# A change to a kernel

A Trainium2 kernel in raw Bass. Each change is traced through the code before it is run; then its result is given, and at the end why.

## The inputs

From the reference program:

~~~python
D_MODEL = 2048
BATCH = 1
SEQ = 256
DEPTH = 1
CTX_LEN = 256
GRID_W = 64
N_DIR = 2
MIX_WIDTH = D_MODEL
GLA_HEADS = 4
GLA_WIDTH = MIX_WIDTH // 2
GLA_DV = GLA_WIDTH // GLA_HEADS
GLA_DK = GLA_DV // 2
GLA_LR = 16
GLA_NORMALIZER = 16.0
MLSTM_HEADS = 4
MLSTM_WIDTH = MIX_WIDTH - GLA_WIDTH
MLSTM_DV = MLSTM_WIDTH // MLSTM_HEADS
MLSTM_DK = MLSTM_DV // 2
CHUNK = 64
D_FF = 128 * ((8 * D_MODEL // 3 + 127) // 128)
CONV_K = 3
EPS = 1e-6
PROJ_SIZES = (GLA_HEADS * GLA_DK, GLA_HEADS * GLA_DK, GLA_WIDTH, GLA_WIDTH, GLA_LR,
              MLSTM_HEADS * MLSTM_DK, MLSTM_HEADS * MLSTM_DK, MLSTM_WIDTH, MLSTM_WIDTH,
              N_DIR * 2 * MLSTM_HEADS)
PROJ_WIDTH = sum(PROJ_SIZES)
PROJ_SPLITS = tuple(int(s) for s in np.cumsum(PROJ_SIZES)[:-1])
DEPTH_2 = 2
PLE_DIM = 256
POOL_EXPAND = 2
E_POOL = POOL_EXPAND * D_MODEL
POOL_WINDOWS = (2, 4, 8, 16)
N_POOL_GROUPS = len(POOL_WINDOWS)
G_POOL = E_POOL // N_POOL_GROUPS
N_HEADS = D_MODEL // 128
V_DIM = 128
def setup_inputs(seed=0):
    out = dict(first_inputs(seed))
    for name, value in second_inputs(seed + 1).items():
        if name != "x":
            out[name + "_2"] = value
    return out
def setup_inputs(seed=0):
    import zlib
    import numpy as np
    out = dict(_drawn_inputs(seed))
    spreads = {}
    factors = {'mlstm_g_norm': 3.092,
     'conv_b': 8.0,
     'post_norm_2': 2.855,
     'pool_scale_2': 3.519,
     'mla_q_norm_2': 6.518,
     'mla_kv_norm_2': 4.033,
     'ple_norm_2': 23.098}
    for name, (base, spread) in spreads.items():
        noise = np.random.default_rng([zlib.crc32(name.encode()), seed]).standard_normal(out[name].shape)
        drawn = base * np.exp(spread * noise) if base else spread * noise
        out[name] = __import__('jax').numpy.asarray(drawn.astype(out[name].dtype))
    for name, factor in factors.items():
        out[name] = (out[name] * factor).astype(out[name].dtype)
    return out
~~~

## The kernel

This version passes the check below. Parts that the changes do not touch are left out, as marked.

~~~python
from contextlib import ExitStack
import numpy as np
import concourse.bass as bass
from concourse import mybir
F32 = mybir.dt.float32
F32R = mybir.dt.float32r
I32 = mybir.dt.int32
I8 = mybir.dt.int8
ALU = mybir.AluOpType
ACT = mybir.ActivationFunctionType
AX = mybir.AxisListType.X
P = 128
D = 2048
KD = D // P
T = 256
HEADS = 4
DK, DV = 128, 256
FF = 5504
KF = FF // P
EPS = 1e-6
# ... lines 21 to 23 left out
WINDOWS = (2, 4, 8, 16)
NH = 16
SM_SCALE = (128 + 64) ** -0.5
LEVELS = (128, 64, 32, 16, 8, 4, 2, 1)
BLOCKS = 16
SLOT = BLOCKS * P
RING, PAIR = 4, 2
ROUNDS = (8, 2, 7, 7)
MGROUPS = max(ROUNDS)
# ... lines 33 to 39 stand in the diff
BASE, COUNT, EVAC = {}, {}, {}
_s = _e = 0
for _n, _c, _v in PHASES:
    BASE[_n], COUNT[_n], EVAC[_n] = _s, _c, _e
    _s, _e = _s + _c, _e + _v
SLOTS = _s
MOD_AT = BASE["mix_out"] + 2
def loads_before(s):
    return EARLY if s < MOD_AT else MSLOTS
VEC, _w = {}, 0
# ... lines 50 to 74 stand in the diff
class Steps:
    def __init__(self, eng, sem, base=0):
        self.eng, self.sem, self.base, self.n = eng, sem, base, 0
    def start(self):
        self.eng.wait_ge(self.sem, self.base)
    def done(self, ins):
        ins.then_inc(self.sem, 1)
        self.n += 1
    def wait(self):
        if self.n:
            self.eng.wait_ge(self.sem, self.base + self.n)
def turns(eng, n, tail=0, lead=0):
    q = max((n - tail) // RING, 0)
    if q > lead + 1:
        for j in range(RING * lead):
            yield j // RING, j % RING
        with eng.Fori(lead, q) as i:
            for r in range(RING):
                yield i, r
    else:
        q = 0
    for j in range(RING * q, n):
        yield j // RING, j % RING
def build(nc, A, out):
    with ExitStack() as ctx:
        sems = {}
        def sem(name):
            if name not in sems:
                sems[name] = ctx.enter_context(nc.semaphore(name))
            return sems[name]
        arena0 = (nc.sbuf_base + 63) // 64 * 64
        ctx.enter_context(nc.sbuf_tensor("arena", [P, (nc.sbuf_usable_end - arena0 - 64) // 4], F32))
        def at(name, cols, kb, dt=F32, rows=P):
            return nc.alloc_sbuf_tensor_at(name, [rows, cols], dt, offset=arena0 + int(kb * KB))
        RAW = [at(f"raw{i}", SLOT, 8 * i) for i in range(RING)]
        HI = [at(f"hi{i}", SLOT, 32 + 8 * i, F32R) for i in range(PAIR)]
        LO = [at(f"lo{i}", SLOT, 48 + 8 * i, F32R) for i in range(PAIR)]
        vec = at("vec", NVEC, 64)
        mods = at("mods", 192, 67.5)
        eye = at("eye", P, 68.25)
        ones = at("ones", P, 68.75)
        ssq = at("ssq", T, 69.25)
        rs = at("rs", T, 70.25)
# ... lines 118 to 120 left out
        wk = lambda name, cols, kb, dt=F32, rows=P: at(name, cols, W0 + kb, dt, rows)
# ... lines 122 to 168 left out
        R = wk("R", KD * T, 134)
        tmpx = wk("tmpx", T, 118)
        tn = wk("tn", KD * T, 118)
        x2h, x2l = wk("x2h", KD * T, 86, F32R), wk("x2l", KD * T, 102, F32R)
        hh, hl = wk("hh", KF * T, 0, F32R), wk("hl", KF * T, 43, F32R)
# ... lines 174 to 178 left out
        UPW = 16 + T
        xph, xpl = wk("xph", KD * T, 96, F32R), wk("xpl", KD * T, 112, F32R)
# ... lines 181 to 183 left out
        up = [wk("up0", UPW, 128), wk("up1", UPW, 129.0625)]
        ws = [wk("ws0", UPW, 130.125), wk("ws1", UPW, 131.1875)]
        pf = wk("pf", T, 132.25)
        gt = [wk("gt0", 2 * T, 128), wk("gt1", 2 * T, 130)]
        O = wk("O", KD * T, 0)
        ot = wk("ot", KD * T, 16)
        pj0 = wk("pj0", KD * T, 32)
# ... lines 191 to 197 stand in the diff
        kpr = wk("kpr", 2 * T, 24)
        kp = wk("kp", 2 * T, 26)
        cs = wk("cs", 2 * T, 28)
        sg2 = wk("sg2", 16 * T, 32)
        lath, latl = wk("lath", 8 * T, 48, F32R), wk("latl", 8 * T, 56, F32R)
        ssqk = wk("ssqk", T, 30)
        rsk = wk("rsk", T, 31)
# ... lines 205 to 225 left out
        PS = [ctx.enter_context(nc.psum_tensor(f"ps{i}", [P, 512], F32)) for i in range(8)]
        raw_loaded = [sem(f"raw_loaded{i}") for i in range(RING)]
        hi_ready, lo_ready = sem("hi_ready"), sem("lo_ready")
        mod_used = sem("mod_used")
        slot_used = sem("slot_used")
        evacuated = sem("evacuated")
        def v(name, j=0, n=1):
            return vec[:, bass.ds(VEC[name] + j, n)] if not isinstance(j, int) else \
                vec[:, VEC[name] + j:VEC[name] + j + n]
        def blk(t, j, n=1):
            return t[:, bass.ds(j * T, n * T)] if not isinstance(j, int) else t[:, j * T:(j + n) * T]
# ... lines 237 to 245 left out
        def _(sp):
# ... lines 247 to 252 left out
            def after_split(q, s, r=None):
                sp.wait_ge(lo_ready, 2 * s + 2)
# ... lines 255 to 276 left out
            sp.dma_start(out, R[:, :]).then_inc(sem("stored"), 16)
            sp.wait_ge(sem("stored"), 16)
        @block.scalar
        def _(act):
            def split(phase, i, r, ahead=2):
                t = where(phase, i, r) + ahead
                if isinstance(t, int) and t >= SLOTS:
                    return
                p = BASE[phase] + r + ahead
                if isinstance(i, int):
                    p += RING * i
                    i = 0
                act.wait_ge(raw_loaded[p % RING], 16 * (i + p // RING + 1 + loads_before(p) // RING))
                if not isinstance(t, int) or t >= 2:
                    act.wait_ge(slot_used, t - 1)
                for h in range(2):
                    c = slice(h * SLOT // 2, (h + 1) * SLOT // 2)
                    act.activation(HI[p % PAIR][:, c], RAW[p % RING][:, c], ACT.Copy).then_inc(hi_ready, 1)
            def round_hi(name, dst, src, quads=4, order=lambda q: q):
                for n in range(quads):
# ... lines 297 to 305 stand in the diff
                    if hi:
                        for b in range(4 * q, 4 * q + 4):
                            ins = act.activation(blk(hi, b), blk(src, b), ACT.Copy, scale=v(gain, b))
                        ins.then_inc(sem("operand_hi"), 1)
                    act.activation(blk(dst, 4 * q, 4), blk(src, 4 * q, 4), ACT.Square).then_inc(sem("squares_ready"), 1)
            def mod_rows(n):
                act.wait_ge(mod_used, MSTART[n + 1])
                act.activation(mrows[n][:, :], PS[7][0:16, :], ACT.Copy).then_inc(sem("mod_rows"), 1)
# ... lines 314 to 316 left out
            for dst, name in ((lvl_words, "lvl"), (rep_sel, "rep_sel"), (sel_if, "sel_if"), (w_lr, "w_lr")):
                act.dma_start(dst[:, :], A[name]).then_inc(sem("tables_loaded"), 16)
# ... lines 319 to 321 left out
            for s in range(2):
                act.activation(sq[s][:, :], blk(xf, KD * s, KD), ACT.Square).then_inc(sem("squares_ready"), 1)
# ... lines 324 to 330 left out
            act.wait_ge(slot_used, BASE["lr"] + 1)
            act.activation(zlr[:, :], PS[0][:, :], ACT.Copy).then_inc(evacuated, 1)
            kview = K[:, :].rearrange("p (s b t) -> p s b t", s=2, b=8)
            for half, scale in ((0, 1.0), (1, DK ** -0.5)):
                for r in range(4):
                    b = 4 * half + r
                    split("key", half, r)
                    act.wait_ge(slot_used, BASE["key"] + b + 1)
                    act.activation(kview[:, :, b, :], PS[b % 2][:, :].rearrange("p (s t) -> p s t", s=2),
                                   ACT.Copy, scale=scale).then_inc(evacuated, 1)
            with act.Fori(0, 2) as i:
                for r in range(8):
                    split("value", 2 * i, r)
                    if r % 4 == 3:
                        act.wait_ge(slot_used, BASE["value"] + 8 * i + r + 1)
                        for tt in range(4):
                            act.activation(V[:, bass.ds(i * 1024 + (tt * 2048 + (r // 4) * 512), 512)],
                                           PS[4 * (r // 4) + tt][:, :], ACT.Copy).then_inc(evacuated, 1)
            for half, scale in ((0, DK ** -0.5), (1, 1.0)):
                for r in range(4):
                    b = 4 * half + r
                    split("query", half, r)
                    act.wait_ge(slot_used, BASE["query"] + b + 1)
                    act.activation(blk(Q, b), PS[b % 2][:, 0:T], ACT.Copy, scale=scale).then_inc(evacuated, 1)
# ... lines 355 to 387 left out
            for g in range(2):
                act.wait_ge(sem("gla_sum"), g + 1)
                act.activation(rgrp[:, g * 512:(g + 1) * 512], PS[4 + g][:, :], ACT.Sqrt, bias=v("eps"),
                               scale=1.0 / DV).then_inc(sem("gla_root"), 1)
# ... lines 392 to 409 left out
            act.dma_start(R[:, :], A["xt"][:, 0:KD * T]).then_inc(sem("R_loaded"), 16)
            for n in range(9):
                h, d = n // 2, n % 2
                if n < 8:
# ... lines 414 to 416 left out
                    for t in range(2, 4):
                        c = t * 64 + 32 * d + h
                        act.activation(W[:, t * T:(t + 1) * T], blk(neg_g, 4 * d + h), ACT.Exp,
                                       bias=gtok[:, c:c + 1]).then_inc(sem("w_ctx"), 1)
                    act.wait_ge(sem("w_arg"), n + 1)
                    act.activation(W[:, 0:2 * T], W[:, 0:2 * T], ACT.Exp).then_inc(sem("w_x"), 1)
                if n >= 2 and d == 0:
                    act.wait_ge(sem("ml_h"), h)
                    act.activation(tmpo[:, :], blk(omix, 2 * h - 2, 2), ACT.Square).then_inc(sem("ml_sq"), 1)
                    act.wait_ge(sem("ml_sum"), h)
                    act.activation(rden[(h - 1) % 2][:, :], PS[7][:, 0:T], ACT.Sqrt, bias=v("eps"),
                                   scale=1.0 / DV).then_inc(sem("ml_root"), 1)
# ... lines 429 to 434 left out
            def ff_silu(j, b):
                act.wait_ge(sem("conv"), 9 * j + 9)
                act.activation(sil[b][:, :], acc[b][:, :], ACT.Silu, bias=v("conv_b", j)).then_inc(sem("ff_silu"), 1)
            def ff_hi(j, b):
                act.wait_ge(sem("ff_made"), j + 1)
                act.activation(blk(hh, j), ht[b][:, :], ACT.Copy).then_inc(sem("ff_hi"), 1)
            for i, r in turns(act, 2 * KF, lead=1):
                split("up", i, r)
                j, b = 2 * i + r // 2, r // 2
                first = isinstance(i, int) and i == 0 and r < 2
                if r % 2 == 0:
# ... lines 446 to 449 left out
                    act.wait_ge(slot_used, where("up", i, r) + 1)
                    if not isinstance(i, int) or i:
                        act.wait_ge(sem("ff_silu"), j - 1)
                    act.activation(pad[b][:, :].rearrange("p (y x) -> p y x", x=66)[:, 1:1 + GRID_H, 1:1 + GRID_W],
                                   PS[r][:, 0:T].rearrange("p (y x) -> p y x", x=GRID_W), ACT.Copy).then_inc(sem("pad_ready"), 1)
                    act.activation(acc[b][:, :], PS[r][:, 0:T], ACT.Copy, scale=v("conv_w", 9 * j + 4)).then_inc(sem("gate_used"), 1)
                elif not first:
# ... lines 457 to 468 stand in the diff
                    u = 2 * i + r // 2
                    if r % 2:
                        act.wait_ge(sem("pool_made"), u + 1)
                        act.activation(blk(ph, u), pf[:, :], ACT.Copy).then_inc(sem("pool_hi"), 1)
                        act.wait_ge(evacuated, EVAC["pool_in"] + (4 * i + (r + 1)))
                        act.activation(blk(sg, u), blk(sg, u), ACT.Silu).then_inc(sem("sg_ready"), 1)
            for i, r in turns(act, 16):
                split("group", i, r)
                s = 4 * i + r
                act.wait_ge(evacuated, EVAC["group"] + s + 1)
                act.activation(blk(y2h, 2 * s, 2), gt[r % 2][:, :], ACT.Copy).then_inc(sem("y2_hi"), 1)
            def p_operand(tag, ptr, pth):
                act.dma_start(ptr[:, :], A["pt"][:, tag * 2 * T:(tag + 1) * 2 * T]).then_inc(sem(f"p{tag}_loaded"), 16)
                act.wait_ge(sem(f"p{tag}_loaded"), 16)
                act.activation(pth[:, :], ptr[:, :], ACT.Copy).then_inc(sem(f"p{tag}_hi"), 1)
            def proj(tag, pj, s):
                split(f"proj{tag}", 0, s)
                act.wait_ge(slot_used, BASE[f"proj{tag}"] + s + 1)
                for b in range(4):
                    ins = act.activation(blk(pj, 8 * s + 2 * b, 2), PS[4 + b][:, :], ACT.Copy)
                ins.then_inc(evacuated, 1)
# ... lines 490 to 495 left out
            def gate(tag, tail=0):
                name = f"plegate{tag}"
                for i, r in turns(act, 16, tail, lead=1):
                    u = 4 * i + r
                    split(name, i, r)
                    act.wait_ge(evacuated, EVAC[name] + u + 1)
                    act.activation(sgt[r % 2][:, :], sgt[r % 2][:, :], ACT.Sigmoid).then_inc(sem(f"gate{tag}_ready"), 1)
# ... lines 503 to 506 left out
            def gated_hi(u):
                act.wait_ge(sem("gate0_used"), u + 2)
                act.activation(blk(xmh, u), blk(R, u), ACT.Copy, scale=v("pre1", u)).then_inc(sem("operand_hi"), 1)
            act.wait_ge(slot_used, BASE["pool_out"])
# ... lines 511 to 523 left out
            act.activation(cs[:, 0:T], ang[1][:, :], ACT.Sin, bias=v("halfpi"), scale=-1.0).then_inc(sem("rope_cs"), 1)
# ... lines 525 to 534 left out
            for s in range(6):
# ... lines 536 to 539 left out
                for b in range(2):
                    dst = blk(qn, 4 * s + 2 * b, 2) if s < 4 else blk(qraw, 2 * b, 2)
# ... lines 542 to 556 left out
            for n in range(NH + 3):
                if n < NH:
# ... lines 559 to 561 left out
                    for t, c in ((0, slice(0, P)), (1, slice(P, 3 * P))):
                        act.activation(p_[n % 3][:, c], s_[n % 2][:, c], ACT.Exp, bias=stat[:, 8 * n + t:8 * n + t + 1],
                                       scale=SM_SCALE, accum_out=stat[:, 8 * n + 2 + t:8 * n + 3 + t]).then_inc(sem("p_exp"), 1)
# ... lines 565 to 582 left out
        def _(dve):
            own = Steps(dve, sem("vector_steps"))
            def split(phase, i, r, ahead=2):
                t = where(phase, i, r) + ahead
                if isinstance(t, int) and t >= SLOTS:
                    return
                p = BASE[phase] + r + ahead
                for h in range(2):
                    c = slice(h * SLOT // 2, (h + 1) * SLOT // 2)
                    dve.wait_ge(hi_ready, 2 * t + h + 1)
                    dve.tensor_tensor(LO[p % PAIR][:, c], RAW[p % RING][:, c], HI[p % PAIR][:, c].bitcast(F32),
                                      ALU.subtract).then_inc(lo_ready, 1)
            def recip(name, dst):
                dve.wait_ge(sem("norm_root"), reached("root", name, 1))
                own.done(dve.reciprocal(dst, dst))
                own.wait()
            def rest(name, q, hi, lo, src, at=None):
                dve.wait_ge(sem("operand_hi"), reached("hi", name, q + 1))
                q = q if at is None else at
                dve.tensor_tensor(blk(lo, 4 * q, 4), blk(src, 4 * q, 4), blk(hi, 4 * q, 4).bitcast(F32),
                                  ALU.subtract).then_inc(sem("operand_rest"), 1)
# ... lines 604 to 623 left out
            def gained_rest(name, q, src, gain, hi, lo):
                dve.wait_ge(sem("operand_hi"), reached("hi", name, q + 1))
                for b in range(4 * q, 4 * q + 4):
                    ins = dve.scalar_tensor_tensor(blk(lo, b), blk(src, b), v(gain, b), blk(hi, b).bitcast(F32),
                                                   ALU.mult, ALU.subtract)
                ins.then_inc(sem("operand_rest"), 1)
            def add_squares(name, src, count=4):
                dve.wait_ge(sem("squares_ready"), reached("squares", name, count))
                dve.tensor_reduce(ssq[:, :], src[:, 0:KD * T].rearrange("p (k t) -> p t k", t=T), AX,
                                  ALU.add).then_inc(sem("ssq_ready"), 1)
# ... lines 634 to 646 left out
                                  ALU.add).then_inc(sem("ssq_ready"), 1)
# ... lines 648 to 691 left out
            for n in range(8):
                step = 1 if n < 4 else -1
                for s, dst in ((0, cumx), (1, cumc)):
                    src = loga[:, n * 512 + s * T:n * 512 + (s + 1) * T][:, ::step]
# ... lines 696 to 763 left out
            own.done(dve.tensor_scalar(ri[:, :], PS[5][0:64, :], v("gate_b", 0)[0:64, :], None, ALU.add))
            own.done(dve.tensor_scalar(rf[:, :], PS[6][0:64, :], v("gate_b", 1)[0:64, :], None, ALU.add))
# ... lines 766 to 791 left out
            for n in range(9):
# ... lines 793 to 808 left out
                if n >= 1:
# ... lines 810 to 820 left out
                    t2 = tmpo[:, :].rearrange("p (a t) -> p a t", t=T)
                    n2 = PS[4 + d][:, :].rearrange("p (a t) -> p a t", t=T)
# ... lines 823 to 845 left out
            for i, r in turns(dve, 16):
# ... lines 847 to 849 left out
                dve.scalar_tensor_tensor(blk(R, u), PS[r % 2][:, 0:T], mods[:, bass.ds(64 + 2 * u, 1)], blk(R, u),
                                         ALU.mult, ALU.add).then_inc(evacuated, 1)
                dve.wait_ge(evacuated, EVAC["mix_out"] + u + 1)
                accumulate(Steps(dve, sem("square_steps"), reached("steps", "n2") + 2 * u), blk(R, u), tmpx)
# ... lines 854 to 858 left out
            def ff_product(j, b):
                dve.wait_ge(sem("ff_silu"), j + 1)
                dve.wait_ge(slot_used, BASE["up"] + 2 * j + 2)
                if not isinstance(j, int) or j >= 2:
                    dve.wait_ge(sem("ff_x"), j - 1)
                dve.tensor_tensor(ht[b][:, :], sil[b][:, :], PS[2 * b + 1][:, 0:T], ALU.mult).then_inc(sem("ff_made"), 1)
            def ff_rest(j, b):
                dve.wait_ge(sem("ff_hi"), j + 1)
                dve.tensor_tensor(blk(hl, j), ht[b][:, :], blk(hh, j).bitcast(F32), ALU.subtract).then_inc(sem("ff_x"), 1)
            TAPS = ((accb, 0), (acc, 1), (accb, 2), (acc, 3), (accb, 6), (acc, 5), (accb, 8), (acc, 7))
            def conv(j, b, steps):
                pv = pad[b][:, :].rearrange("p (y x) -> p y x", x=66)
                for n in steps:
                    if n >= 2:
                        dve.wait_ge(sem("conv"), 9 * j + (n if n == 8 else n - 1))
                    if n == 8:
                        dve.tensor_tensor(acc[b][:, :], acc[b][:, :], accb[b][:, :], ALU.add).then_inc(sem("conv"), 1)
                        continue
                    total, t = TAPS[n]
# ... lines 878 to 880 left out
                    ins = dve.tensor_scalar(a3, window, tap, None, ALU.mult) if n == 0 else \
                        dve.scalar_tensor_tensor(a3, window, tap, a3, ALU.mult, ALU.add)
                    ins.then_inc(sem("conv"), 1)
            for i, r in turns(dve, 2 * KF, lead=1):
                split("up", i, r)
                j, b = 2 * i + r // 2, r // 2
                first = isinstance(i, int) and i == 0 and r < 2
                if r % 2 == 0:
                    if not first:
                        ff_product(j - 1, 1 - b)
                    dve.wait_ge(sem("gate_used"), j + 1)
                    if not isinstance(j, int) or j >= 2:
                        dve.wait_ge(sem("conv"), 9 * j - 9)
                    conv(j, b, range(5))
                else:
                    conv(j, b, range(5, 9))
                    if not first:
# ... lines 898 to 927 stand in the diff
                        if r % 2:
                            dve.wait_ge(slot_used, where("pool_in", i, r) + 1)
                            dve.tensor_tensor(blk(sg, u), PS[r][:, 0:T], rs[:, :], ALU.mult).then_inc(evacuated, 1)
                            dve.wait_ge(sem("pool_hi"), u + 1)
                            dve.tensor_tensor(blk(pl, u), pf[:, :], blk(ph, u).bitcast(F32), ALU.subtract).then_inc(sem("pool_x"), 1)
                            continue
                        buf = up[r // 2]
                        st = Steps(dve, sem("window_steps"), 8 * sum(range(2, g + 2)) + (g + 2) * (u - 8 * g))
                        dve.wait_ge(slot_used, where("pool_in", i, r) + 1)
                        dve.wait_ge(sem("pool_x"), u)
                        dve.tensor_tensor(buf[:, 16:UPW], PS[r][:, 0:T], rs[:, :], ALU.mult).then_inc(evacuated, 1)
                        dve.wait_ge(evacuated, EVAC["pool_in"] + (4 * i + (r + 1)))
                        src = buf
                        for l in range(g + 1):
                            dst, lag = ws[l % 2], 1 << l
                            st.done(dve.tensor_tensor(dst[:, 16:UPW], src[:, 16:UPW], src[:, 16 - lag:UPW - lag], ALU.add))
                            st.wait()
                            src = dst
                        st.done(dve.tensor_tensor(src[:, 16:32], src[:, 16:32], v("corr", 16 * g, 16), ALU.mult))
                        st.wait()
                        dve.scalar_tensor_tensor(pf[:, :], src[:, 16:UPW], 1.0 / WINDOWS[g], buf[:, 16:UPW],
                                                 ALU.mult, ALU.subtract).then_inc(sem("pool_made"), 1)
            dve.wait_ge(sem("sg_ready"), 32)
            for i, r in turns(dve, 16):
                split("group", i, r)
                s = 4 * i + r
                dve.wait_ge(slot_used, where("group", i, r) + 1)
# ... lines 955 to 959 left out
                ins.then_inc(evacuated, 1)
                dve.wait_ge(sem("y2_hi"), s + 1)
                dve.tensor_tensor(blk(y2l, 2 * s, 2), gt[r % 2][:, :], blk(y2h, 2 * s, 2).bitcast(F32),
                                  ALU.subtract).then_inc(sem("y2_x"), 1)
            def p_rest(tag, ptr, pth, ptl):
                dve.wait_ge(sem(f"p{tag}_hi"), 1)
                dve.tensor_tensor(ptl[:, :], ptr[:, :], pth[:, :].bitcast(F32), ALU.subtract).then_inc(sem(f"p{tag}_x"), 1)
            def after_block(tag, squares, xh_, xl_):
                split(f"proj{tag}", 0, 0)
                recip(f"post{tag}", rs[:, :])
                for q in range(5):
                    if q < 4:
                        for b in range(4 * q, 4 * q + 4):
                            own.done(dve.scalar_tensor_tensor(blk(O, b), blk(O, b), v(f"post{tag}", b), rs[:, :], ALU.mult, ALU.mult))
                        own.wait()
                        dve.tensor_tensor(blk(R, 4 * q, 4), blk(R, 4 * q, 4), blk(O, 4 * q, 4), ALU.add).then_inc(sem("part_ready"), 1)
# ... lines 976 to 992 left out
                    dve.wait_ge(sem("operand_hi"), reached("hi", "m", 1) + u)
                    dve.scalar_tensor_tensor(blk(xml, u), blk(R, u), v("pre1", u), blk(xmh, u).bitcast(F32),
                                             ALU.mult, ALU.subtract).then_inc(sem("operand_rest"), 1)
# ... lines 996 to 1021 left out
            own.done(dve.tensor_scalar(ang[0][:, :], ang[2][:, :], v("invf"), None, ALU.mult))
# ... lines 1023 to 1047 left out
            for j in range(26):
                split("mla_in", j // 4, j % 4)
                dst = blk(ql, j) if j < 8 else blk(kpr, j - 8) if j < 10 else blk(sg2, j - 10)
# ... lines 1051 to 1065 left out
            dve.wait_ge(sem("operand_rest"), reached("x", "lat", 2))
# ... lines 1067 to 1078 left out
            for n in range(NH + 4):
# ... lines 1080 to 1091 left out
                if 1 <= n <= NH:
# ... lines 1093 to 1096 left out
                    own.wait()
# ... lines 1098 to 1106 left out
                if n >= 4:
                    h = n - 4
                    dve.wait_ge(sem("y3_hi"), h + 1)
                    dve.tensor_tensor(blk(y3l, h), yt[h % 2][:, :], blk(y3h, h).bitcast(F32), ALU.subtract).then_inc(sem("y3_x"), 1)
            clear_ssq()
            p_rest(1, ptr1, pth1, ptl1)
            for i, r in turns(dve, 16):
                split("mla_out", i, r)
                u = 4 * i + r
                dve.wait_ge(evacuated, EVAC["mla_out"] + u + 1)
                accumulate(Steps(dve, sem("square_steps"), reached("steps", "post1") + 2 * u), blk(O, u), tmpq)
# ... lines 1118 to 1120 left out
        def _(pe):
            def mm3(o, wh, wl, ah, al, start, stop, swap=False):
                kw = dict(skip_group_check=True)
                if swap:
                    pe.matmul(o, ah, wh, start=start, stop=False, **kw)
                    pe.matmul(o, ah, wl, start=False, stop=False, **kw)
                    return pe.matmul(o, al, wh, start=False, stop=stop, **kw)
                pe.matmul(o, wh, ah, start=start, stop=False, **kw)
                pe.matmul(o, wh, al, start=False, stop=False, **kw)
                return pe.matmul(o, wl, ah, start=False, stop=stop, **kw)
            def slot(phase, i, r, product, count=BLOCKS):
                s = where(phase, i, r)
                p = (BASE[phase] + r) % PAIR
                for n in range(count):
                    if n % (count // 2) == 0:
                        pe.wait_ge(lo_ready, 2 * s + n // (count // 2) + 1)
                    c = slice(n * SLOT // count, (n + 1) * SLOT // count)
                    ins = product(n, HI[p][:, c], LO[p][:, c])
                ins.then_inc(slot_used, 1)
# ... lines 1140 to 1146 stand in the diff
                    return mm3(PS[bank][:, 0:T], h, l, blk(ah, n), blk(al, n), n == 0, n == 15)
                slot(phase, i, r, product)
            def out_major(phase, i, r, ah, al, operand=None):
                u = 4 * i + r
                if not isinstance(u, int) or EVAC[phase] + u - 1 > 0:
                    pe.wait_ge(evacuated, EVAC[phase] + u - 1)
                out_block(phase, i, r, ah, al, r % 2, operand)
            def sum_squares(name, kind, o=None, src=None):
                done = dict(SHARED[kind])[name]
                pe.wait_ge(sem({"steps": "square_steps", "ssq": "ssq_ready"}[kind]), reached(kind, name, done))
                src = ssq[:, :] if src is None else src
                o = PS[2][:, 0:T] if o is None else o
                pe.matmul(o, ones[:, :], src, start=True, stop=True, skip_group_check=True).then_inc(sem("norm_sum"), 1)
            def add_squares(name, src, o, quads=4):
                per = dict(SHARED["squares"])[name] // quads
                for q in range(quads):
                    pe.wait_ge(sem("squares_ready"), reached("squares", name, per * (q + 1)))
                    for b in range(KD // quads * q, KD // quads * (q + 1)):
                        ins = pe.matmul(o, ones[:, :], blk(src, b), start=b == 0, stop=b == KD - 1, skip_group_check=True)
                ins.then_inc(sem("norm_sum"), 1)
            def mod_block(u, n, place, g, start=False, stop=False):
                k = 4 * (u % 4) + n
                lo = k * MW + 2 * (MGROUPS - 1 - g)
                ins = pe.matmul(PS[7][0:16, :], cwin[:, lo:lo + 16], RAW[place][:, n * 512:(n + 1) * 512], start=start, stop=stop,
                                skip_group_check=True)
# ... lines 1172 to 1179 left out
            def fill(count):
                for _ in range(count):
# ... lines 1182 to 1185 left out
                    if n == 0:
                        pe.wait_ge(raw_loaded[q % RING], 16 * (q // RING + 1))
# ... lines 1188 to 1191 left out
            pe.wait_ge(sem("ssq_ready"), reached("ssq", "n1", 2))
            pe.wait_ge(sem("ones_ready"), 1)
            pe.matmul(PS[2][:, :], ones[:, :], ssqx[:, :], start=True, stop=True).then_inc(sem("norm_sum"), 1)
# ... lines 1195 to 1204 left out
                        pe.wait_ge(sem("operand_rest"), reached("x", "x1", n // 2 + 2))
# ... lines 1206 to 1244 left out
            for d in range(2):
# ... lines 1246 to 1255 left out
                for g in range(2):
                    if d:
                        pe.wait_ge(sem("state_ready"), 2)
                    for h in (2 * g, 2 * g + 1):
                        for t in range(2):
                            ins = pe.matmul(PS[2 + g][:, (h % 2) * DV:(h % 2 + 1) * DV], kend_t[:, t * 512 + h * P:t * 512 + (h + 1) * P],
                                            V[:, (2 + t) * 2048 + h * DV:(2 + t) * 2048 + (h + 1) * DV], start=t == 0, stop=t == 1,
                                            skip_group_check=True)
# ... lines 1264 to 1266 left out
            for n in range(2 * NL):
# ... lines 1268 to 1277 left out
                for a in range(4 if l == 0 else 8):
# ... lines 1279 to 1284 left out
                    ins = pe.matmul(o, qk[n % 2][:, ck:ck + P], qk[n % 2][:, cq:cq + P], start=True, stop=True,
                                    skip_group_check=True)
# ... lines 1287 to 1350 left out
            for n in range(9):
                h, d = n // 2, n % 2
                if n < 8:
# ... lines 1354 to 1359 left out
                    for a in range(3):
                        if a == 2 and n:
                            pe.wait_ge(sem("ml_taken"), n)
                        for t in range(4):
# ... lines 1364 to 1366 left out
                            ins = pe.matmul(o, w, W[:, t * T:(t + 1) * T], start=t == 0, stop=t == 3, skip_group_check=True)
                    ins.then_inc(sem("ml_done"), 1)
                if n >= 2 and d == 0:
# ... lines 1370 to 1374 left out
                    for a in range(2):
                        ins = pe.matmul(PS[7][:, 0:T], ones[:, :], tmpo[:, a * T:(a + 1) * T], start=a == 0, stop=a == 1)
                    ins.then_inc(sem("ml_sum"), 1)
            for i, r in turns(pe, 16, lead=1):
                out_major("mix_out", i, r, yh, yl, "y")
            sum_squares("n2", "steps")
            for i, r in turns(pe, 2 * KF, lead=1):
# ... lines 1382 to 1391 stand in the diff
                        PS[n // 2][:, (n % 2) * T:(n % 2 + 1) * T], h, l, blk(ah, u), blk(al, u), first and n % 2 == 0, False))
                for r in range(4):
                    one(0, r, r, first=r == 0)
                n = COUNT[phase] // 4
                with pe.Fori(1, n) as i:
                    for r in range(4):
# ... lines 1398 to 1411 stand in the diff
                pe.wait_ge(evacuated, EVAC["group"] + u - 1)
                slot("group", i, r, lambda n, h, l: mm3(
                    PS[r % 2][:, (n // 8) * T:(n // 8 + 1) * T], h, l, blk(ph, 8 * i + n % 8), blk(pl, 8 * i + n % 8),
                    n % 8 == 0, n % 8 == 7))
            pe.wait_ge(sem("y2_x"), 16)
            k_major("pool_out", y2h, y2l)
            def proj(tag, pth, ptl, s):
                if s:
                    pe.wait_ge(evacuated, EVAC[f"proj{tag}"] + 1)
                slot(f"proj{tag}", 0, s, lambda n, h, l: mm3(
                    PS[4 + n // 4][:, (n // 2 % 2) * T:(n // 2 % 2 + 1) * T], h, l, blk(pth, n % 2), blk(ptl, n % 2),
                    n % 2 == 0, n % 2 == 1))
            def gate(tag, gh, gl, tail=0):
                for i, r in turns(pe, 16, tail, lead=1):
# ... lines 1426 to 1442 left out
            pe.wait_ge(sem("operand_rest"), reached("x", "lat", 2))
            pe.wait_ge(evacuated, EVAC["uq"])
            for name, n_slots, first in (("uq", 6, 0), ("uk", 4, 4)):
                for s in range(n_slots):
                    e = EVAC[name] + (s - 1)
                    pe.wait_ge(evacuated, e)
# ... lines 1449 to 1451 left out
            for s in range(4):
                pe.wait_ge(evacuated, EVAC["uv"] + s - 1)
# ... lines 1454 to 1459 left out
            pe.wait_ge(evacuated, EVAC["mla_out"])
            pe.wait_ge(sem("q_rot"), 2)
            for n in range(NH + 3):
                if n < NH:
# ... lines 1464 to 1466 left out
                    for t in range(2):
# ... lines 1468 to 1470 left out
                        for a in range(2):
                            ins = pe.matmul(o, qp[row:row + 32, (4 * a + m) * T + t * P:(4 * a + m) * T + (t + 1) * P],
                                            kp[row:row + 32, a * T:a * T + (t + 1) * P], start=False, stop=a == 1,
                                            skip_group_check=True)
# ... lines 1475 to 1483 left out
                if n >= 3:
# ... lines 1485 to 1492 left out
                    pe.matmul(o[:, P:T], vb, w[:, 2 * P:3 * P], start=False, stop=True,
                              skip_group_check=True).then_inc(sem("pv_done"), 1)
            pe.wait_ge(sem("y3_x"), 16)
            for i, r in turns(pe, 16):
# ... lines 1497 to 1499 left out
            sum_squares("post1", "steps")
            proj(1, pth1, ptl1, 1)
            gate(1, fxh, fxl, tail=4)
def blocks(w, outs=None):
    k, n = w.shape
    return w.reshape(k // P, P, n // P, P).transpose(2, 1, 0, 3)
def slots(w):
    b = blocks(w)
# ... lines 1508 to 1513 stand in the diff
    k, n = w.shape
    return w.reshape(k // 512, 4, P, n // 512, 512).transpose(3, 0, 2, 1, 4).reshape(-1, P, SLOT)
def rows(a):
    return a.reshape(-1, P).T
def tokens(a):
    t, f = a.shape
    return a.reshape(t, f // P, P).transpose(2, 1, 0).reshape(P, -1)
def lay_out(x):
    A = {}
    w_in = x["w_in"][0]
    gq, gk, gv, gg, glr, mq, mk, mv, mo, mg = np.split(w_in, np.cumsum(
        [512, 512, 1024, 1024, 16, 512, 512, 1024, 1024]), axis=1)
    up_w = x["w_up"][0]
    gate_up = blocks(up_w).reshape(2, KF, P, SLOT).transpose(1, 0, 2, 3).reshape(2 * KF, P, SLOT)
    mi = x["mla_w_in_2"][0]
    k1, k2 = mi[:, 1024:1056], mi[:, 1056:1088]
    uq = x["mla_w_uq_2"][0].reshape(512, NH, 192)
    pe1 = uq[:, :, 128:160].reshape(512, 4, 1, P)
    pe2 = uq[:, :, 160:192].reshape(512, 4, 1, P)
    ukv = x["mla_w_ukv_2"][0].reshape(512, NH, 256)
    grp = x["pool_w_group_2"][0]
# ... lines 1535 to 1541 stand in the diff
              slots(np.concatenate([mi[:, :1024]] + [k1] * 4 + [k2] * 4 + [mi[:, 1088:]], 1)),
              slots(uq[:, :, :128].reshape(512, 2048)),
              slots(np.concatenate([pe1, pe2], 2).reshape(512, 1024)),
              slots(ukv[:, :, :128].reshape(512, 2048)), wide_slots(ukv[:, :, 128:].reshape(512, 2048)),
              slots(x["mla_w_out_2"][0]), slots(x["ple_w_proj_2"][1]), slots(x["ple_w_gate_2"][1])]
    w = np.concatenate(parts)
    A["weights"] = np.concatenate([mod[:EARLY], w[:MOD_AT], mod[EARLY:], w[MOD_AT:]])
    assert w.shape[0] == SLOTS and mod.shape[0] == MSLOTS
    c2 = np.stack([rows(x["c"][0]), rows(x["c_ctx"])], 2).reshape(P, 2 * KD)
    gate_b = np.zeros((P, 2), np.float32)
    for d in range(2):
        gate_b[32 * d:32 * d + HEADS] = x["mlstm_b_gate"][0, d].T
    one = np.ones((P, 1), np.float32)
    invf = (np.float32(10000.0) ** (-np.arange(0, 64, 2, dtype=np.float32) / np.float32(64))).astype(np.float32)
    corr = np.concatenate([w / np.minimum(np.arange(16) + 1, w) for w in WINDOWS]).astype(np.float32)
    cols = {"c2": c2, "b_mod": rows(x["b_mod"][0]), "g1": rows(x["g_norm1"][0]), "g2": rows(x["g_norm2"][0]),
            "gfin": rows(x["g_final"]), "conv_w": x["conv_w"][0].reshape(9, KF, P).transpose(2, 1, 0).reshape(P, -1),
            "conv_b": rows(x["conv_b"][0]), "lr_b": rows(x["gla_b_lr"][0].reshape(-1)), "gla_g": rows(x["gla_g_norm"][0]),
            "ml_g": rows(x["mlstm_g_norm"][0]), "pre0": rows(x["pre_norm_2"][0]), "pre1": rows(x["pre_norm_2"][1]),
# ... lines 1561 to 1567 stand in the diff
    A["pt"] = np.concatenate([tokens(x["p_2"][0, 0]), tokens(x["p_2"][1, 0])], 1)
    A["pos"] = np.broadcast_to(x["positions_2"].astype(np.int32, copy=False), (P, T))
    A["w_lr"] = x["gla_w_lr"][0].transpose(1, 0, 2).reshape(16, 8 * P)
    i, j = np.arange(P)[:, None], np.arange(P)[None, :]
    lv = []
    for d in range(2):
        for h in LEVELS[1:]:
# ... lines 1575 to 1577 left out
    rep = np.zeros((64, 8, P), np.float32)
    for n in range(8):
        rep[32 * (n // 4) + n % 4, n] = 1.0
    A["rep_sel"] = rep.reshape(64, -1)
    sel = np.zeros((32, 2, 64), np.float32)
# ... lines 1583 to 1606 left out
~~~

## The check

Each version is built for the chip and then run in the instruction-level simulator with its race detector on. The run must end, and the outputs must be finite and agree with the reference within bounds. A version can fail by a data race, a semaphore race, a deadlock, NaN or inf, wrong values, a read of memory that it has not written, or a refusal by the build. The simulator fills memory that was never written with NaN and refuses most reads of bytes that still belong to an earlier tile. The race detector takes semaphore waits and drains, with what follows from them, as order. Queue order serves between TensorE's matmuls and transposes, except in the row-tile case below; on another engine it does not order a compute instruction's write after an earlier compute instruction's read, whatever the distance. It also counts as data races, when nothing orders them, two engines on one PSUM bank and 32-partition quadrant, reads included; two matmuls from different row tiles of one tiling mode into one bank and quadrant; and two Pool instructions in which different Q7 cores both read or both write the same 16 partitions, the cores being counted from each operand's start partition. A wait on an engine's compute instruction covers its earlier compute instructions. Most reads of SBUF or PSUM bytes last written under another tensor's name are refused, padding included.

## Change 1, to the kernel above

~~~diff
--- before.py
+++ after.py
@@ -33,7 +33,7 @@
 MSTART = [4 * sum(ROUNDS[:n]) for n in range(len(ROUNDS) + 1)]
 EARLY, MSLOTS = MSTART[2], MSTART[-1]
 PHASES = [("lr", 1, 1), ("key", 8, 8), ("value", 16, 16), ("query", 8, 8),
-          ("gate", 16, 16), ("mix_out", 16, 16), ("up", 2 * KF, 0), ("down", KF, 0),
+          ("gate", 16, 16), ("mix_out", 16, 16), ("up", 2 * KF, 0), ("down", KF, 16),
           ("pool_in", 64, 64), ("group", 16, 16), ("pool_out", 32, 0), ("proj0", 2, 2),
           ("plegate0", 16, 16), ("mla_in", 26, 26), ("uq", 6, 6), ("uk", 4, 4), ("uv", 4, 4),
           ("mla_out", 16, 16), ("proj1", 2, 2), ("plegate1", 16, 16)]
@@ -50,25 +50,27 @@
 for _n, _c in [("c2", 2 * KD), ("b_mod", 96), ("g1", 16), ("g2", 16), ("gfin", 16), ("conv_w", 9 * KF),
                ("conv_b", KF), ("lr_b", 8), ("gla_g", 2), ("ml_g", 2), ("pre0", 16), ("pre1", 16),
                ("post0", 16), ("post1", 16), ("pscale", 32), ("ple0", 16), ("ple1", 16),
-               ("q_norm", 4), ("kv_norm", 4), ("gate_b", 2), ("eps", 1), ("invf", 1), ("halfpi", 1),
+               ("q_norm", 4), ("kv_norm", 4), ("gate_b", 2), ("eps", 1), ("invf", 1), ("halfpi", 1), ("eps2", 1),
                ("corr", 64)]:
     VEC[_n] = _w
     _w += _c
 NVEC = _w
 KB = 1024
+def down_ended(s):
+    return [o for o in range(KD) if (KF * (o + 1) - 1) // BLOCKS == s]
 FILL = (16, 4, 4, 4, 12, 12, 48)
 TWO_PI = (6.28125, 0.00193500518798828125, float(2 * np.pi - 6.28125 - 0.00193500518798828125))
 SHARED = {
     "sum": [(n, 1) for n in ("n1", "n2", "nf", "np", "post0", "ple0", "m", "q", "kv", "post1", "ple1")],
-    "root": [(n, 1) for n in ("n1", "n2", "nf", "np", "post0", "ple0", "m", "q", "kv", "post1", "ple1")],
+    "root": [(n, 1) for n in ("n1", "n2", "np", "nf", "post0", "ple0", "m", "q", "kv", "post1", "ple1")],
     "ssq": [("n1", 2)] + [(n, 1) for n in ("np", "ple0", "ple1")],
-    "part": [(n, 4) for n in ("nf", "np", "ple0", "ple1")],
-    "squares": [("n1", 2), ("nf", 4), ("np", 4), ("post0", 8), ("ple0", 4), ("ple1", 4)],
+    "part": [(n, 4) for n in ("ple0", "ple1")],
+    "squares": [("n1", 2), ("post0", 8), ("ple0", 4), ("ple1", 4)],
     "steps": [("n2", 32), ("m", 32), ("q", 8), ("kv", 8), ("post1", 32)],
 }
 SHARED["made"] = [("x1", 8), ("y", 4), ("n2", 4), ("lat", 2)]
 for _k in ("hi", "x"):
-    SHARED[_k] = [("x1", 8), ("y", 4), ("n2", 4), ("np", 4), ("ple0", 4), ("m", 16), ("lat", 2), ("ple1", 4)]
+    SHARED[_k] = [("x1", 8), ("y", 4), ("n2", 4), ("np", 16), ("ple0", 4), ("m", 16), ("lat", 2), ("ple1", 4)]
 def reached(kind, name, n=0):
     names = [a for a, _ in SHARED[kind]]
     return sum(c for _, c in SHARED[kind][:names.index(name)]) + n
@@ -191,7 +193,9 @@
         pth0, ptl0, ptr0 = wk("pth0", 2 * T, 48, F32R), wk("ptl0", 2 * T, 50, F32R), wk("ptr0", 2 * T, 52)
         gxh, gxl = wk("gxh", KD * T, 64, F32R), wk("gxl", KD * T, 80, F32R)
         sgt = [wk("sgt0", T, 54), wk("sgt1", T, 55)]
-        sqp = wk("sqp", KD * T, 64)
+        t1 = [wk("t1a", T, 86), wk("t1b", T, 87)]
+        t2 = [wk("t2a", T, 88), wk("t2b", T, 89)]
+        ssqn, rs1, gp = wk("ssqn", T, 90), wk("rs1", T, 91), wk("gp", KD, 92)
         rsq = wk("rsq", T, 14.5)
         xmh, xml = wk("xmh", KD * T, 96, F32R), wk("xml", KD * T, 112, F32R)
         ql = wk("ql", 8 * T, 16)
@@ -297,9 +301,9 @@
                     act.wait_ge(sem("operand_made"), reached("made", name, n + 1))
                     q = order(n)
                     act.activation(blk(dst, 4 * q, 4), blk(src, 4 * q, 4), ACT.Copy).then_inc(sem("operand_hi"), 1)
-            def root(name, dst, src, n):
+            def root(name, dst, src, n, eps="eps"):
                 act.wait_ge(sem("norm_sum"), reached("sum", name, 1))
-                act.activation(dst, src, ACT.Sqrt, bias=v("eps"), scale=1.0 / n).then_inc(sem("norm_root"), 1)
+                act.activation(dst, src, ACT.Sqrt, bias=v(eps), scale=1.0 / n).then_inc(sem("norm_root"), 1)
             def square(name, dst, src, gain=None, hi=None):
                 for q in range(4):
                     act.wait_ge(sem("part_ready"), reached("part", name, q + 1))
@@ -457,12 +461,17 @@
                     ff_hi(j - 1, 1 - b)
             ff_silu(KF - 1, 0)
             ff_hi(KF - 1, 0)
-            for i, r in turns(act, KF):
-                split("down", i, r)
-            square("nf", tn, R)
-            root("nf", rs[:, :], PS[0][:, 0:T], D)
-            square("np", sqp, R, "pre0", xph)
-            root("np", rs[:, :], PS[4][:, 0:T], D)
+            for s in range(KF):
+                split("down", s // RING, s % RING)
+                for o in down_ended(s):
+                    act.wait_ge(evacuated, EVAC["down"] + o + 1)
+                    act.activation(blk(xph, o), blk(R, o), ACT.Copy, scale=gp[:, o:o + 1]).then_inc(sem("operand_hi"), 1)
+                    if o >= 2:
+                        act.wait_ge(sem("down_sum"), 2 * (o - 1))
+                    act.activation(t1[o % 2][:, :], blk(R, o), ACT.Square).then_inc(sem("down_sq"), 1)
+                    act.activation(t2[o % 2][:, :], blk(R, o), ACT.Square, scale=v("gfin", o)).then_inc(sem("down_sq"), 1)
+            root("np", rs[:, :], PS[6][:, T:2 * T], D, "eps2")
+            root("nf", rs1[:, :], PS[6][:, 0:T], D)
             with act.Fori(0, 16) as i:
                 for r in range(4):
                     split("pool_in", i, r)
@@ -898,30 +907,42 @@
                         ff_rest(j - 1, 1 - b)
             ff_product(KF - 1, 0)
             ff_rest(KF - 1, 0)
-            for i, r in turns(dve, KF):
-                split("down", i, r)
-            dve.wait_ge(slot_used, BASE["down"] + KF)
-            for b in range(KD):
-                ins = dve.scalar_tensor_tensor(blk(R, b), PS[b // 2][:, (b % 2) * T:(b % 2 + 1) * T],
-                                               mods[:, 160 + 2 * b:161 + 2 * b], blk(R, b), ALU.mult, ALU.add)
-                if b % 4 == 3:
-                    ins.then_inc(sem("part_ready"), 1)
-            recip("nf", rs[:, :])
-            for q in range(5):
-                if q < 4:
-                    for b in range(4 * q, 4 * q + 4):
-                        ins = dve.scalar_tensor_tensor(blk(R, b), blk(R, b), v("gfin", b), rs[:, :], ALU.mult, ALU.mult)
-                    ins.then_inc(sem("part_ready"), 1)
-                if q:
-                    gained_rest("np", q - 1, R, "pre0", xph, xpl)
-            add_squares("np", sqp)
             for t in (up[0], up[1], ws[0]):
                 own.done(dve.memset(t[:, :], 0.0))
             dve.memset(ws[1][:, :], 0.0).then_inc(sem("ups_zeroed"), 1)
+            own.done(dve.tensor_tensor(gp[:, :], v("gfin", 0, KD), v("pre0", 0, KD), ALU.mult))
+            own.wait()
+            def down_rest(o):
+                dve.wait_ge(sem("operand_hi"), reached("hi", "np", o + 1))
+                dve.scalar_tensor_tensor(blk(xpl, o), blk(R, o), gp[:, o:o + 1], blk(xph, o).bitcast(F32),
+                                         ALU.mult, ALU.subtract).then_inc(sem("operand_rest"), 1)
+                dve.wait_ge(sem("down_sq"), 2 * o + 2)
+                if o:
+                    dve.wait_ge(sem("down_sum"), 2 * o)
+                for total, t in ((ssq, t1), (ssqn, t2)):
+                    ins = dve.tensor_tensor(total[:, :], total[:, :], t[o % 2][:, :], ALU.add) if o else \
+                        dve.tensor_copy(total[:, :], t[0][:, :])
+                    ins.then_inc(sem("down_sum"), 1)
+            for s in range(KF):
+                split("down", s // RING, s % RING)
+                for o in down_ended(s):
+                    if o < KD - 1:
+                        dve.wait_ge(sem("down_out"), o + 1)
+                    else:
+                        dve.wait_ge(slot_used, BASE["down"] + KF)
+                    dve.scalar_tensor_tensor(blk(R, o), PS[4 + o % 2][:, 0:T], mods[:, 160 + 2 * o:161 + 2 * o], blk(R, o),
+                                             ALU.mult, ALU.add).then_inc(evacuated, 1)
+                    if o:
+                        down_rest(o - 1)
+            down_rest(KD - 1)
+            dve.wait_ge(sem("down_sum"), 2 * KD)
+            dve.scalar_tensor_tensor(ssqn[:, :], ssq[:, :], EPS, ssqn[:, :], ALU.mult, ALU.add).then_inc(sem("ssq_ready"), 1)
             dve.wait_ge(sem("ups_zeroed"), 1)
             recip("np", rs[:, :])
+            recip("nf", rs1[:, :])
             for g in range(4):
                 with dve.Fori(4 * g, 4 * g + 4) as i:
+                    dve.scalar_tensor_tensor(blk(R, i), blk(R, i), v("gfin", i), rs1[:, :], ALU.mult, ALU.mult)
                     for r in range(4):
                         split("pool_in", i, r)
                         u = 2 * i + r // 2
@@ -1140,7 +1161,7 @@
             def out_block(phase, i, r, ah, al, bank, operand=None):
                 def product(n, h, l):
                     if operand and isinstance(i, int) and i + r == 0:
-                        if operand == "m":
+                        if operand in ("m", "np"):
                             pe.wait_ge(sem("operand_rest"), reached("x", operand, n + 1))
                         elif n % 4 == 0:
                             pe.wait_ge(sem("operand_rest"), reached("x", operand, n // 4 + 1))
@@ -1382,10 +1403,20 @@
                 if not isinstance(i, int) or i:
                     pe.wait_ge(sem("ff_made" if r % 2 else "gate_used"), 2 * i + (r // 2 - 1))
                 out_block("up", i, r, x2h, x2l, r, "n2")
-            pe.wait_ge(sem("gate_used"), KF)
-            pe.wait_ge(sem("ff_made"), KF)
-            pe.wait_ge(sem("ff_x"), KF)
-            pe.wait_ge(sem("norm_root"), reached("root", "n2", 1))
+            for c in range(KF * KD):
+                s, b, o, k = BASE["down"] + c // BLOCKS, c % BLOCKS, c // KF, c % KF
+                if k == 0 and o >= 2:
+                    pe.wait_ge(evacuated, EVAC["down"] + o - 1)
+                if o == 0 and k in (0, KF - 2, KF - 1):
+                    pe.wait_ge(sem("ff_x"), max(k, KF - 3) + 1)
+                if b % 8 == 0:
+                    pe.wait_ge(lo_ready, 2 * s + b // 8 + 1)
+                w = slice(b * P, (b + 1) * P)
+                ins = mm3(PS[4 + o % 2][:, 0:T], HI[s % PAIR][:, w], LO[s % PAIR][:, w], blk(hh, k), blk(hl, k), k == 0, k == KF - 1)
+                if b == BLOCKS - 1:
+                    ins.then_inc(slot_used, 1)
+                elif k == KF - 1:
+                    ins.then_inc(sem("down_out"), 1)
             def k_major(phase, ah, al):
                 def one(i, r, u, first=False):
                     return slot(phase, i, r, lambda n, h, l: mm3(
@@ -1398,14 +1429,14 @@
                         one(i, r, 4 * i + r)
                 for u in range(4 * n, COUNT[phase]):
                     one(n, u % 4, u)
-            k_major("down", hh, hl)
-            add_squares("nf", tn, PS[0][:, 0:T])
             for i, r in turns(pe, 64, lead=1):
                 if not isinstance(i, int) or i:
                     pe.wait_ge(evacuated, EVAC["pool_in"] + (4 * i + (r - 3)))
                 out_block("pool_in", i, r, xph, xpl, r, "np")
                 if isinstance(i, int) and i + r == 0:
-                    sum_squares("np", "ssq", PS[4][:, 0:T])
+                    pe.wait_ge(sem("ssq_ready"), reached("ssq", "np", 1))
+                    pe.matmul(PS[6][:, 0:T], ones[:, :], ssq[:, :], start=True, stop=True, skip_group_check=True).then_inc(sem("norm_sum"), 1)
+                    pe.matmul(PS[6][:, T:2 * T], ones[:, :], ssqn[:, :], start=True, stop=True, skip_group_check=True).then_inc(sem("norm_sum"), 1)
             for i, r in turns(pe, 16):
                 u = 4 * i + r
                 pe.wait_ge(sem("pool_x"), 8 * i + 8)
@@ -1508,6 +1539,8 @@
     n, _, kb, _ = b.shape
     per = BLOCKS // kb
     return b.reshape(n // per, per, P, kb, P).transpose(0, 2, 1, 3, 4).reshape(n // per, P, SLOT)
+def stream_slots(w):
+    return blocks(w).transpose(0, 2, 1, 3).reshape(-1, BLOCKS, P, P).transpose(0, 2, 1, 3).reshape(-1, P, SLOT)
 def k_slots(w):
     return w.reshape(-1, P, SLOT)
 def wide_slots(w):
@@ -1535,7 +1568,7 @@
     mod = wide_slots(x["w_mod"][0])
     parts = [slots(np.concatenate([glr, mg, np.zeros((D, P - 32), np.float32)], 1)),
              slots(gk), slots(mk), wide_slots(np.concatenate([gv, mv], 1)), slots(gq), slots(mq), slots(gg), slots(mo),
-             slots(x["w_out"][0]), gate_up, k_slots(x["w_down"][0]),
+             slots(x["w_out"][0]), gate_up, stream_slots(x["w_down"][0]),
              slots(x["pool_w_in_2"][0]).reshape(2, 32, P, SLOT).transpose(1, 0, 2, 3).reshape(64, P, SLOT)]
     parts += [slots(g) for g in grp]
     parts += [k_slots(x["pool_w_out_2"][0]), slots(x["ple_w_proj_2"][0]), slots(x["ple_w_gate_2"][0]),
@@ -1561,7 +1594,7 @@
             "post0": rows(x["post_norm_2"][0]), "post1": rows(x["post_norm_2"][1]), "pscale": rows(x["pool_scale_2"][0]),
             "ple0": rows(x["ple_norm_2"][0]), "ple1": rows(x["ple_norm_2"][1]), "q_norm": rows(x["mla_q_norm_2"][0]),
             "kv_norm": rows(x["mla_kv_norm_2"][0]), "gate_b": gate_b, "eps": one * np.float32(EPS),
-            "invf": np.tile(invf, 4)[:, None], "halfpi": one * np.float32(np.pi / 2), "corr": one * corr[None]}
+            "invf": np.tile(invf, 4)[:, None], "halfpi": one * np.float32(np.pi / 2), "eps2": one * np.float32(EPS * EPS), "corr": one * corr[None]}
     A["vec"] = np.concatenate([cols[n] for n in VEC], 1).astype(np.float32, copy=False)
     A["eye"] = np.eye(P, dtype=np.float32)
     A["xt"] = np.concatenate([tokens(x["x"][0]), tokens(x["ctx"][0])], 1)
~~~

### Trace

1. Hunks in order.
- PHASES: "down" evacuations go from 0 to 16, so later EVAC bases rise by 16.
- VEC gains "eps2", placed before "corr"; NVEC grows by 1.
- `down_ended` lists the output blocks ending in slot s. SHARED: root order np, nf; "part" and "squares" lose nf, np; hi/x for np go 4 to 16.
- Buffers: `sqp` goes; t1, t2 (86..90), ssqn 90, rs1 91, gp 92 arrive.
- ACT: `root` takes eps; the down loop makes xph and squares.
- DVE: down loop with PS[4], PS[5], R, ssq, ssqn; the gfin multiply moves into pool_in.
- PE: output-major down over PS[4], PS[5]; norm sums into PS[6].
- Host: `stream_slots`, "eps2" column.

2. vec space. The columns are c2 32, b_mod 96, g1, g2, gfin 48, conv_w 387, conv_b 43, lr_b 8, gla_g 2, ml_g 2, pre0..post1 64, pscale 32, ple 32, q/kv 8, gate_b 2, and four singles, corr 64. Sums: 32+96=128, 176, 563, 606, 614, 616, 618, 682, 714, 746, 754, 756, 760, 824. At 4 bytes that is 3296 bytes; vec runs from 64 KB to 67.5 KB, 3584 bytes. It fits. The host dict puts "eps2" under its name and concatenates in VEC order, so the columns agree.

3. Weight layout. `blocks(w)` is (n-block, partition, k-block, col) after transpose(2,1,0,3): axes (n, p, k, c). `transpose(0,2,1,3)` gives (n,k,p,c); reshape(-1,16,P,P) groups 16 consecutive (n,k) pairs; transpose gives (slot,p,b,c). With 43 k-blocks and 16 outputs, c = o*43+k, 688/16 = 43 slots. PE uses o=c//KF, k=c%KF, b=c%16. It matches.

4. `down_ended`: o=0 ends at 42, slot 2; o=1 at 85, slot 5; o=2 at 128, slot 8 (b=0); o=15 at 687, slot 42. One output each at most, as 43>16. b=15 at k=42 needs 43(o+1)-1 ≡ 15 mod 16, so 11(o+1) ≡ 0, o=15 only. So `down_out` gets 15 increments, o=0..14, in order; the last uses slot_used. DVE's `down_out >= o+1` is met by in-order PE completion.

5. Does PE's slot protocol hold? It waits `lo_ready` at 2s+1 and 2s+2 at b=0 and 8, as `slot` does with s absolute. HI/LO index is s%PAIR with absolute s; `slot` uses (BASE+r)%PAIR, same parity since RING is even. The tail `turns(act, KF)` previously split with (j//4, j%4); now the same with ints. ACT's split with i int sets p += 4i, i=0, so the raw count is p//RING+1+loads//RING: consistent with integers elsewhere.

6. Deadlock question: splits are ahead by 2. ACT at s splits slot s+2 after waiting slot_used for s (t-1 relative, absolute value s+1, meaning slot s done). Then for o ended in s it waits for `evacuated` o+1. DVE at s splits s+2, waits down_out or slot_used, evacuates, then down_rest(o-1), which needs operand_hi of o-1 and down_sq 2o: both by ACT at an earlier slot. ACT squares of o need down_sum 2(o-1), from DVE's down_rest(o-2), executed after evacuation o-1. That precedes. PE at o>=2, k=0 waits evacuated o-1, i.e. outputs 0..o-2. Output o-2 is evacuated by DVE at its ending slot, after splitting s+2, which needs hi of s+2, needing slot_used s+1 = slot s complete. Output o starts 43 blocks after o-1 starts, at least two slots beyond; slot s ends before that. Take o=2: start c=86, slot 5, b=6. Evacuation of o=0 comes in DVE's s=2 iteration, after the split of 4, which needs slot 2 done. Fine. At o=15: DVE at s=42 splits pool_in's slots first, needing hi of it, by ACT after slot 42 done. Fine. No cycle.

7. Evacuated count: `EVAC["down"]+o-1` at o=2 is EVAC+1: output 0 gone. The prior phase "up" has 0 evacuations so the base equals the total through mix_out, its last 16 increments by DVE in mix_out. PS[4], PS[5] alternate: PE writes bank 4+o%2 while DVE reads the other. For o=0 and 1, who last used banks 4 and 5? The "up" phase uses banks r=0..3. The mLSTM phase read PS[4+d] before; DVE's reads there precede its mix_out evacuations, and PE waited on those (mix_out waits evacuated, up waits gate_used). ACT's reads of PS[4], PS[5] in GLA lie before too. Closed as an order through mix_out: `pe.wait_ge(evacuated...)` covers earlier DVE instructions.

8. ff_x waits: at o=0, k=0: max(0,40)+1 = 41; k=41: 42; k=42: 43. So hh/hl blocks 0..40 are covered at k=0, then 41, 42. hh written by ACT with ff_hi, observed by DVE before ff_x. Removed waits: gate_used, ff_made and norm_root n2. Banks 0..3 are not written in down; pool_in later writes them at r=0..3, for i=0 with no evacuation wait. ff_x 43 covers DVE's reads of PS[1], PS[3]; ACT's reads of PS[0], PS[2] come before silu, which ff_product awaits. Bank 2 for the n2 root: ACT read before up's pads. Good.

9. Overlaps. Work offsets: hh 0..43, hl 43..86. t1 at 86..88, t2 88..90, ssqn 90, rs1 91, gp 92, all over x2h (86..102), xph 96..112 over x2h and x2l (102..118), xpl 112..128. x2h/x2l are read by PE in "up" until its last slot. DVE's gp write at 92 comes after ff_product(KF-1), which waits slot_used BASE["up"]+2*42+2 = 86, the last up slot. So all up matmuls are done. ACT's first xph write follows evacuated, after DVE's wait. Good. R 134..150; pad/acc/sil buffers lie in left-out lines; up0 at 128 was zeroed after ff work before too.

10. Does gp get read safely? `own.wait()` orders DVE; ACT reads gp after `evacuated`, which follows. ups memsets moved before down: up0/up1/ws at 128..132.25 in the FF phase hold perhaps pad or acc or ht; ACT readers finish by ff_hi(42), which DVE's ff_rest awaited. ACT's acc read is the silu itself, which ff_product awaits. DVE's own reads of ht in ff_rest(42) before memset: a write after an earlier read on DVE is not ordered by queue. Previously between them stood the waits of the down splits and slot_used after ff_x. 
 That order is gone: `ff_rest(KF - 1, 0)` reads ht[0], then `own.done(dve.memset(...))` writes 128..129.0625 with no DVE wait on ff_x between. The placement of ht is left out, so whether ht[0] reaches 128 cannot be read. The other FF buffers are safe: sil[0] is read before ff_made, which ACT awaits before ff_hi; pad, acc and accb reads lie before conv's last count. This stays an open exposure limited to ht[0].

11. t1, t2 reuse. ACT at o=2 waits down_sum >= 2, both copies of o=0 done; at o=15 it waits 28, sums 0..13 done. DVE's add at o waits down_sum 2*o, so its own read-modify-write is complete. At o=0 `tensor_copy` writes ssq and ssqn fully before any read. `down_sq >= 2*o+2` closes the read side.

12. R ordering. DVE's evacuation writes R block o; ACT waits evacuated o+1; down_rest waits operand_hi from ACT. The later gfin multiply writes blk(R, i) in place. DVE's own reads are covered by `dve.wait_ge(sem("down_sum"), 2 * KD)`, ACT's squares by norm_root. Trips 4g..4g+3 over g=0..3 hit i=0..15, once each.

13. Arithmetic. The old chain is x·gfin/r1 with r1² = ss/D+eps, then a norm. Combined: sqrt(A/D + eps·ss/D + eps²), A = Σ(gfin·x)². ssqn = ssq·EPS + ssqn, with bias eps2 = EPS². It is exact. xph carries gfin·pre0 through gp, and pool_in multiplies by rs. R takes gfin·rs1.

14. Counts. norm_sum: ssq first, then ssqn; `root("np")` waits the sum through np, so both are complete, and PS[6] is not being written when read. root order np, nf matches ACT's two calls and DVE's two recips. ssq_ready target is 2+1 = 3, one new increment. operand_hi and operand_rest each give 16, matching SHARED. part_ready and squares_ready lost both their producers and entries.

15. PS[6] has two start=True matmuls at disjoint columns. The Trainium skill's PSUM page states that first_mm clears bits, not data, over the bank, so the first sum survives; neither half accumulates again. The scalar_tensor_tensor has one PSUM input, as that page allows.

16. Weighing: the counts, bank turns, norm algebra and slot layout close. The riskiest new access is the early memset of up0 after ff_rest's ht[0] read; it would be a data race only if the unseen ht lies past 128 KB. The new xph write over x2h closes by ff_product's `slot_used` wait. A pass is forecast, with that race as the chief alternative.

Verdict before the run: it passes the check (chance of passing: 60 in 100).

### Result

The version was refused by the build.

~~~text
AssertionError: tensor_copy partition size mismatch: AP[0] has 128 partitions, AP[1] has 2 partitions
  line 1636, in kernel: build(nc, aps, out)
  line 591, in build: @block.vector
  line 936, in _: down_rest(o - 1)
  line 924, in down_rest: dve.tensor_copy(total[:, :], t[0][:, :])
~~~

## Trying a fix

The message says that `t[0]` has 2 partitions. In the vector block, `t2 = tmpo[:, :].rearrange("p (a t) -> p a t", t=T)` makes `t2` local to that block. `down_rest` therefore reads this view, and index 0 removes its partition axis, leaving a = 2 by T. The change set this off by reusing the name. The view's other uses are left out, so the buffers take new names instead, `t1` included. Two later suspected hazards are mended too. `rs1` at 91 is read in every `pool_in` trip, yet 64..96 likely holds `sg`, whose block 27 would be written at i = 13. After the two sums `ssq` is free, so it holds that root. Step 10's open `ht[0]` read gets an `ff_x` wait before the memsets.

~~~diff
--- before.py
+++ after.py
@@ -194,7 +194,7 @@
         gxh, gxl = wk("gxh", KD * T, 64, F32R), wk("gxl", KD * T, 80, F32R)
         sgt = [wk("sgt0", T, 54), wk("sgt1", T, 55)]
-        t1 = [wk("t1a", T, 86), wk("t1b", T, 87)]
-        t2 = [wk("t2a", T, 88), wk("t2b", T, 89)]
-        ssqn, rs1, gp = wk("ssqn", T, 90), wk("rs1", T, 91), wk("gp", KD, 92)
+        down_sq1 = [wk("t1a", T, 86), wk("t1b", T, 87)]
+        down_sq2 = [wk("t2a", T, 88), wk("t2b", T, 89)]
+        ssqn, rs1, gp = wk("ssqn", T, 90), ssq, wk("gp", KD, 92)
         rsq = wk("rsq", T, 14.5)
         xmh, xml = wk("xmh", KD * T, 96, F32R), wk("xml", KD * T, 112, F32R)
@@ -469,6 +469,6 @@
                     if o >= 2:
                         act.wait_ge(sem("down_sum"), 2 * (o - 1))
-                    act.activation(t1[o % 2][:, :], blk(R, o), ACT.Square).then_inc(sem("down_sq"), 1)
-                    act.activation(t2[o % 2][:, :], blk(R, o), ACT.Square, scale=v("gfin", o)).then_inc(sem("down_sq"), 1)
+                    act.activation(down_sq1[o % 2][:, :], blk(R, o), ACT.Square).then_inc(sem("down_sq"), 1)
+                    act.activation(down_sq2[o % 2][:, :], blk(R, o), ACT.Square, scale=v("gfin", o)).then_inc(sem("down_sq"), 1)
             root("np", rs[:, :], PS[6][:, T:2 * T], D, "eps2")
             root("nf", rs1[:, :], PS[6][:, 0:T], D)
@@ -908,4 +908,5 @@
             ff_product(KF - 1, 0)
             ff_rest(KF - 1, 0)
+            dve.wait_ge(sem("ff_x"), KF)
             for t in (up[0], up[1], ws[0]):
                 own.done(dve.memset(t[:, :], 0.0))
@@ -920,5 +921,5 @@
                 if o:
                     dve.wait_ge(sem("down_sum"), 2 * o)
-                for total, t in ((ssq, t1), (ssqn, t2)):
+                for total, t in ((ssq, down_sq1), (ssqn, down_sq2)):
                     ins = dve.tensor_tensor(total[:, :], total[:, :], t[o % 2][:, :], ALU.add) if o else \
                         dve.tensor_copy(total[:, :], t[0][:, :])
~~~

With the new names, `down_rest` reaches the real [P, T] buffers, so the partition counts agree. The scalar engine overwrites `ssq` only after `norm_sum` covers both matmuls, and the vector engine's last `pool_hi` wait covers its final read of the root. The `ff_x` wait asks for 43 increments already issued. No space or semaphore count grows. The tensor block was not yet built, and the left-out placements could still hide another overlap. Chance of passing: 77 in 100.

The patched version passed the check.

The run confirms the patch for the check; it was not run on a chip. The renaming cures the fault and gives up no part of the change. Putting `rs1` on `ssq` and adding the `ff_x` wait rest on left-out placements of `sg` and `ht`. Neither is proven necessary, and the wait may be more order than needed. Renaming the vector block's own `t2` would also mend the clash, but left-out lines may use it.

## Why change 1 failed

The deciding rule is Python scoping: an assignment anywhere in a function makes the name local to the whole function, unless a `global` or `nonlocal` statement names it, and closures defined inside it read that local value, not the one in `build`. The assignment is in the printed code; the partition check is the build's. Before the change there was no `down_rest` to read that name as a pair of buffers, so the mLSTM code's local `t2` did no harm.

On a chip. The build refuses this version, so no program exists and nothing reaches a chip.

The trace in hindsight. Step 11 went wrong. It followed `t1` and `t2` as the new buffers and closed the o = 0 case with "`tensor_copy` writes ssq and ssqn fully", without resolving which object `t2` names inside the vector function. The printed mLSTM assignment to `t2` stands there, before `down_rest`, and would have shown it.

Step 9 placed the buffers by address and checked no name either. It also compared `rs1` at 91 only with buffers of the up and down phases, not with `sg`, `ph` and `pl`, which pool_in writes while the gfin multiply still reads `rs1`. Their addresses are in left-out lines, so whether they meet 91 cannot be read directly. It is likely, since the three hold 96 blocks of 1 KB and the printed places of `xph`, `xpl`, `up` and `R` leave them little beyond 0..96. The patched version puts `rs1` on `ssq`. Step 16 named the early memset as the riskiest access and so passed over both the name and `rs1`.

The `ht[0]` suspicion of step 10 stays open. The first build stopped before any simulation, and the patched version waits on `ff_x` before the memsets, so neither of these two shows whether that wait was needed.

To carry over. When a change adds short names in an enclosing function, search each nested function that uses them for an assignment to the same name, since one assignment makes the name local there, and closures defined inside then see that local value.
